# A change to a kernel

A Trainium2 kernel in raw Bass. Each change is traced through the code before it is run; then its result is given, and at the end why.

## The inputs

From the reference program:

~~~python
D_MODEL = 1024
BATCH = 1
SEQ = 256
DEPTH = 4
N_MIXERS = 3
N_CONV_LAYERS = (DEPTH + 2) // 3
N_POOL_LAYERS = (DEPTH + 1) // 3
N_ATTN_LAYERS = DEPTH // 3
CONV_WIDTH = 3
POOL_WINDOWS = (2, 4, 8, 16)
N_POOL_GROUPS = len(POOL_WINDOWS)
POOL_GROUP_CH = D_MODEL // N_POOL_GROUPS
HEAD_DIM = 128
N_HEADS = D_MODEL // (2 * HEAD_DIM)
Q_BLOCK = 128
NUM_BUCKETS = 32
MAX_DISTANCE = 128
D_FF = ((8 * D_MODEL // 3 + 255) // 256) * 256
EPS = 1e-6
DEPTH_2 = 2
D_MIX = D_MODEL
ATT_HEAD_DIM = 64
ATT_WIDTH = D_MIX // 2
ATT_HEADS = ATT_WIDTH // ATT_HEAD_DIM
DILATED_GROUPS = ((128, 1), (512, 4), (2048, 16))
ROPE_THETA = 500000.0
ROPE_DIM = ATT_HEAD_DIM // 4
MLSTM_WIDTH = D_MIX - ATT_WIDTH
MLSTM_HEADS = 4
MLSTM_HEAD_DIM = MLSTM_WIDTH // MLSTM_HEADS
MLSTM_CHUNK = 64
CONV_WIDTH_2 = 5
N_GATES = 4
IN_WIDTH = 3 * ATT_WIDTH + 4 * MLSTM_WIDTH + N_GATES * MLSTM_HEADS
D_FF_2 = ((8 * D_MODEL // 3 + 127) // 128) * 128
N_NORMS = 6
NORM_EPS = 1e-6
NEG_BIG = -1e30
def setup_inputs(seed=0):
    out = dict(first_inputs(seed))
    for name, value in second_inputs(seed + 1).items():
        if name != "x":
            out[name + "_2"] = value
    return out
def setup_inputs(seed=0):
    import zlib
    import numpy as np
    out = dict(_drawn_inputs(seed))
    spreads = {}
    factors = {'conv_b_2': 8.0}
    for name, (base, spread) in spreads.items():
        noise = np.random.default_rng([zlib.crc32(name.encode()), seed]).standard_normal(out[name].shape)
        drawn = base * np.exp(spread * noise) if base else spread * noise
        out[name] = __import__('jax').numpy.asarray(drawn.astype(out[name].dtype))
    for name, factor in factors.items():
        out[name] = (out[name] * factor).astype(out[name].dtype)
    return out
~~~

## The kernel

This version passes the check below. Parts that the changes do not touch are left out, as marked.

~~~python
from contextlib import ExitStack
import numpy as np
import concourse.bass as bass
from concourse import mybir
F32 = mybir.dt.float32
F32R = mybir.dt.float32r
ALU = mybir.AluOpType
ACT = mybir.ActivationFunctionType
AX = mybir.AxisListType
P = 128
S = 256
H = S // P
D = 1024
KC = D // P
FF = 2816
W = 256
UNIT = KC * W
EPS = 1e-6
LO_RING = 6
HI_RING = 4
H_BUFFERS = 3
CONV_FIRST = (0, 3, 7, 10)
FFN_STEPS = FF // W
LAMBDA_INIT = 0.8 - 0.6 * float(np.exp(-0.3 * 2))
BIG = 2.0 ** 99
NB = 32
# ... lines 27 to 32 stand in the diff
    t["ident"] = np.eye(P)
    t["tri"] = np.stack([i[:, None] <= i[None, :], i[:, None] >= i[None, :], np.ones((P, P), bool)], 1)
# ... lines 35 to 41 stand in the diff
    angle = np.arange(S, dtype=np.float32)[:, None] * freq[None, :]
    cos, sin = np.cos(angle).astype(np.float32), np.sin(angle).astype(np.float32)
    c, s, rot = np.ones((P, S)), np.zeros((P, S)), np.zeros((P, P))
    for m in range(P):
        d = m % 64
        if d < 2 * half:
            c[m], s[m] = cos[:, d % half], sin[:, d % half]
            if d < half:
                rot[m + half, m] = -1
            else:
                rot[m - half, m] = 1
    t["rotary"] = np.stack([c * 0.125, s * 0.125, c, s], 1)
    t["rot"] = rot
    q = (np.arange(H)[None, :, None] * P + i[:, None, None])
    k = np.arange(S)[None, None, :]
    count = (abs(q - k) <= 64) * 1.0 + ((q - k) % 4 == 0) + ((q - k) % 16 == 0)
    t["count"] = count
    t["none"] = np.where(count > 0, 0.0, -BIG)
    tt = np.arange(S)
    windows = np.zeros((4, S, S), np.float32)
    for g, w in enumerate((2, 4, 8, 16)):
        lo, hi = np.maximum(tt - w // 2, 0), np.minimum(tt + w - 1 - w // 2, S - 1)
        inside = (tt[:, None] >= lo[None, :]) & (tt[:, None] <= hi[None, :])
        windows[g] = inside * (np.float32(1) / (hi - lo + 1).astype(np.float32))[None, :] - np.eye(S)
    t["windows"] = windows.reshape(4, H, P, S).transpose(2, 1, 0, 3)
    rel = np.arange(2 * S) - (S - 1)
    n = abs(rel)
    large = 8 + (np.log(np.maximum(n, 1).astype(np.float32) / 8) / np.float32(np.log(16)) * 8).astype(np.int32)
    bucket = np.where(rel > 0, 16, 0) + np.where(n < 8, n, np.minimum(large, 15))
    hot = np.zeros((P, 2 * S))
    hot[bucket, np.arange(2 * S)] = 1
    t["bucket"] = hot
    at, cols, parts = {}, 0, []
    for name, a in t.items():
        a = np.asarray(a, np.float32).reshape(P, -1)
        at[name] = (cols, a.shape[1])
        cols += a.shape[1]
        parts.append(a)
# ... lines 80 to 108 left out
    loads, slots, before, last = [], [], [], [None] * (HI_RING + 1)
# ... lines 110 to 132 left out
def build(nc, a, tab_at, tables, out, only=None):
# ... lines 134 to 154 left out
    with ctx:
        def sb(name, shape, dt=F32, scope=ctx):
            return scope.enter_context(nc.sbuf_tensor(name, shape, dt))
# ... lines 158 to 196 left out
            pool_y = sb("pool_y", [P, H, D], scope=g)
            sb("below_windows", [P, D], scope=g)
            windows = sb("windows", [P, H, 4, S], scope=g)
            pool_scale = sb("pool_scale", [P, D], scope=g)
        with ExitStack() as g:
            qT = sb("qT", [P, KC, S], scope=g)
            kT = sb("kT", [P, KC, S], scope=g)
            v_tok = sb("v_tok", [P, H, D], scope=g)
            bias = sb("bias", [P, 4, H, S], scope=g)
            probs = [sb(f"probs{i}", [P, H, S], scope=g) for i in range(4)]
            aT = [sb(f"aT{i}", [P, 2, S], scope=g) for i in range(2)]
            subln = sb("subln", [P, W], scope=g)
            lam_in = sb("lam_in", [P, 4, P], scope=g)
            lam_prod = sb("lam_prod", [P, P], scope=g)
            lam_prod2 = sb("lam_prod2", [P, P], scope=g)
            lam = sb("lam", [P, 6], scope=g)
            neg_max = sb("neg_max", [P, 4, H], scope=g)
            exp_sum = sb("exp_sum", [P, 4, H], scope=g)
            coef = sb("coef", [P, 2, 2, H], scope=g)
            o_sum = sb("o_sum", [P, 2, H], scope=g)
            o_mean = sb("o_mean", [P, 2, H], scope=g)
            o_rstd = sb("o_rstd", [P, 2, H], scope=g)
        with ExitStack() as g:
            mqk = sb("mqk", [P, 8, S], scope=g)
            v_ext = sb("v_ext", [P, H, 4, 130], scope=g)
            out_gate = sb("out_gate", [P, H, 512], scope=g)
            aqk = sb("aqk", [P, 8, S], scope=g)
            av = sb("av", [P, H, 512], scope=g)
            cbuf = [sb(f"cbuf{i}", [P, 2, S + 4], scope=g) for i in range(2)]
            conv_tmp = sb("conv_tmp", [P, 2, S], scope=g)
            heads_out = sb("heads_out", [P, 4, S], scope=g)
            rope = [heads_out[:, 2 * i:2 * i + 2, :] for i in range(2)]
            rope_c = sb("rope_c", [P, 2, S], scope=g)
            rope_s = sb("rope_s", [P, 2, S], scope=g)
            cell_gain = sb("cell_gain", [P, 512], scope=g)
            rotary = sb("rotary", [P, 4, S], scope=g)
            rot = sb("rot", [P, P], scope=g)
# ... lines 234 to 240 stand in the diff
            wg_hi = sb("wg_hi", [P, KC, 16], F32R, g)
            wg_lo = sb("wg_lo", [P, KC, 16], F32R, g)
            gbias = sb("gbias", [P, 16], scope=g)
            gates = sb("gates", [P, H, 2, 2, 4], scope=g)
            f_abs = sb("f_abs", [P, H, 2, 4], scope=g)
            f_exp = sb("f_exp", [P, H, 2, 4], scope=g)
            f_ln = sb("f_ln", [P, H, 2, 4], scope=g)
            logf = sb("logf", [P, H, 2, 4], scope=g)
# ... lines 249 to 256 stand in the diff
            wmat = [sb(f"wmat{i}", [P, S + P], scope=g) for i in range(2)]
            den = sb("den", [P, 2, H], scope=g)
            den_max = sb("den_max", [P, 2, H], scope=g)
            den_inv = sb("den_inv", [P, 2, H], scope=g)
            cell_sum = sb("cell_sum", [P, 8], scope=g)
            cell_mean = sb("cell_mean", [P, 8], scope=g)
            cell_rstd = sb("cell_rstd", [P, 8], scope=g)
            a_prob = [sb(f"a_prob{i}", [P, H, S], scope=g) for i in range(3)]
            run_src = a_prob[0][0:4, :, :]
            a_probT = [sb(f"a_probT{i}", [P, 2, S], scope=g) for i in range(2)]
            a_max = sb("a_max", [P, 3, H], scope=g)
            a_sum = sb("a_sum", [P, 3, H], scope=g)
            a_inv = sb("a_inv", [P, 3, H], scope=g)
        prod = h_full
        cell = Y[:, :, 0:512]
        cell_sq = Y[:, :, 512:D]
        psum = ctx.enter_context(nc.psum_tensor("psum", [P, 8, 512], F32))
        def bank(b):
            return psum[:, b, :]
        def pair(b):
            return psum[:, b, :].rearrange("p (c n) -> p c n", c=2)
        def acc(h):
            return psum[:, 2 * h:2 * h + 2, :].rearrange("p b n -> p (b n)")
        raw_loaded = [sem(f"raw_loaded{i}") for i in range(LO_RING)]
        hi_ready = sem("hi_ready")
        lo_ready = sem("lo_ready")
        unit_used = sem("unit_used")
        x_loaded = [sem(f"x_loaded{h}") for h in range(H)]
        gain_post_loaded = sem("gain_post_loaded")
        gain_pre_loaded = sem("gain_pre_loaded")
        ident_loaded = sem("ident_loaded")
        conv_rows_loaded = sem("conv_rows_loaded")
        bias_loaded = sem("bias_loaded")
        ss_ready = sem("ss_ready")
        rstd_ready = sem("rstd_ready")
        x_ready = sem("x_ready")
        xn_ready = sem("xn_ready")
# ... lines 294 to 332 left out
        run_split = sem("run_split")
# ... lines 334 to 341 left out
        dec_done = sem("dec_done")
# ... lines 343 to 351 left out
        def _(sp):
            def load(u, source):
                if u >= LO_RING:
                    sp.wait_ge(unit_used, u - LO_RING + 1)
                dst = raw[u % LO_RING][:].rearrange("p (c n) -> p c n", c=source.shape[1])
                sp.dma_start(dst, source).then_inc(raw_loaded[u % LO_RING], 16)
            def load_pair(u, sources, b, cols):
                sp.wait_ge(unit_used, u - LO_RING + 1)
                dst = raw[u % LO_RING][:].rearrange("p (c g n) -> p c g n", c=KC // 2, g=2)
                part = slice(b * KC // 2, (b + 1) * KC // 2)
                for g in range(2):
                    sp.dma_start(dst[:, :, g, :], sources[g][:, part, cols]).then_inc(raw_loaded[u % LO_RING], 16)
# ... lines 364 to 368 left out
            load(0, chunks(a["conv_w_in"][0])[:, :, D:D + W])
# ... lines 370 to 375 left out
            for st in stages:
                u = st["u0"]
                if st["kind"] == "ffn":
# ... lines 379 to 383 left out
                    for v in sorted(units):
                        i, part = units[v]
                        cols = slice(i * W, (i + 1) * W)
                        if part < 2:
                            load_pair(v, (w_gate, w_up), part, cols)
                        else:
                            load(v, chunks(w_down[cols, :]))
                elif st["kind"] == "conv":
                    ia = st["layer"] // 3
                    w_in, w_out = chunks(a["conv_w_in"][ia]), a["conv_w_out"][ia]
                    for i in range(D // W):
                        for part in (1, 2, 0):
                            c0 = part * D + i * W
                            if u:
                                load(u, w_in[:, :, c0:c0 + W])
                            u += 1
                        if i == 1:
                            load(u, chunks(w_out[0:W, :]))
                            u += 1
                    for i in range(1, D // W):
                        load(u + i - 1, chunks(w_out[i * W:(i + 1) * W, :]))
                elif st["kind"] == "pool":
                    load(u, chunks(a["pool_w"][0].rearrange("g c d -> (g c) d")))
                elif st["kind"] == "attn":
                    w_in, w_out = chunks(a["attn_w_qkv"][0]), a["attn_w_o"][0]
                    for i, (part, c) in enumerate(ATTN_UNITS):
                        c0 = ATTN_PARTS[part] + c * W
                        load(u + i, w_in[:, :, c0:c0 + W])
                    for i in range(4):
                        load(u + 12 + i, chunks(w_out[i * W:(i + 1) * W, :]))
                else:
                    w_in, w_out = chunks(a["mix_w_in_2"][st["layer"]]), a["mix_w_out_2"][st["layer"]]
                    for i, (part, c) in enumerate(MIX_UNITS):
                        c0 = MIX_PARTS[part] + c * W
                        load(u + i, w_in[:, :, c0:c0 + W])
                    for i in range(4):
                        load(u + 14 + i, chunks(w_out[i * W:(i + 1) * W, :]))
# ... lines 421 to 425 left out
        def _(pe):
            seen = Seen()
            def three(dst, l_hi, l_lo, r_hi, r_lo, first, last, loose=False):
                pe.matmul(dst, l_hi, r_hi, start=first, stop=False, skip_group_check=loose)
                pe.matmul(dst, l_hi, r_lo, start=False, stop=False, skip_group_check=loose)
                return pe.matmul(dst, l_lo, r_hi, start=False, stop=last, skip_group_check=loose)
# ... lines 432 to 434 left out
            def feature_unit(u, b):
                hi, lo = unit_there(u, KC)
                for c in range(2):
                    cols = slice(c * P, (c + 1) * P)
                    for k in range(KC):
                        mm = three(pair(b)[:, c, :], hi[:, k, cols], lo[:, k, cols],
                                   xT_hi[:, k, :], xT_lo[:, k, :], k == 0, k == KC - 1)
                mm.then_inc(unit_used, 1)
            def token_half(u, b, h, rows_come=False):
                hi, lo = unit_there(u, KC)
                rows = slice(h * P, (h + 1) * P)
                for k in range(KC):
                    if rows_come and k % 4 == 0:
                        pe.wait_ge(xt_ready, seen.next(xt_ready))
                    mm = three(pair(b)[:, h, :], xT_hi[:, k, rows], xT_lo[:, k, rows],
                               hi[:, k, :], lo[:, k, :], k == 0, k == KC - 1)
                return mm
            def feature_half(u, b, c):
                hi, lo = unit_there(u, KC)
                cols = slice(c * P, (c + 1) * P)
                for k in range(KC):
                    mm = three(pair(b)[:, c, :], hi[:, k, cols], lo[:, k, cols],
# ... lines 457 to 476 left out
            def out_half(u, x_hi, x_lo, h, first, last, between=None):
                hi, lo = unit_there(u, 2)
                rows = slice(h * P, (h + 1) * P)
                for half in range(2):
                    cols = slice(half * 512, (half + 1) * 512)
                    for k in range(2):
                        mm = three(bank(2 * h + half), x_hi[:, k, rows], x_lo[:, k, rows],
                                   hi[:, k, cols], lo[:, k, cols], first and k == 0, last and k == 1,
# ... lines 485 to 493 left out
            def transpose_rows(h, banks=(0, 1)):
                for b in banks:
                    pe.wait_ge(xn_ready, seen.next(xn_ready))
                    for j in range(4):
                        k = 4 * b + j
                        mm = pe.transpose(bank(2 * h + b)[:, j * P:(j + 1) * P],
# ... lines 500 to 518 left out
            def ffn(u):
                def part(i, b, h, rows_come=False):
                    v = block_units(u, i)[b]
                    hi, lo = unit_there(v, KC // 2)
                    if rows_come:
                        pe.wait_ge(xt_ready, seen.next(xt_ready))
                    rows = slice(h * P, (h + 1) * P)
                    for n in range(KC // 2):
                        k = b * KC // 2 + n
                        mm = three(bank(4 + 2 * (i % 2) + h), xT_hi[:, k, rows], xT_lo[:, k, rows],
                                   hi[:, n, :], lo[:, n, :], k == 0, k == KC - 1)
# ... lines 530 to 594 left out
            def pool(u):
# ... lines 596 to 598 left out
                for g in range(4):
                    for c in range(2):
                        f = slice((2 * g + c) * P, (2 * g + c + 1) * P)
# ... lines 602 to 605 left out
                hi, lo = unit_there(u, KC)
                for h in range(H):
                    rows = slice(h * P, (h + 1) * P)
                    for g in range(4):
                        if h == 0:
                            pe.wait_ge(xt_ready, seen.next(xt_ready))
                        for k in range(2):
                            c = 2 * g + k
                            mm = three(acc(h)[:, g * W:(g + 1) * W], xT_hi[:, c, rows], xT_lo[:, c, rows],
                                       hi[:, c, :], lo[:, c, :], k == 0, k == 1)
# ... lines 616 to 689 left out
            def mix(u):
                b_in, b_rope, b_at, b_head, b_num = (seen.now(s) for s in (in_read, rope_done, at_ready, head_ready,
                                                                          num_read))
                def gate_half(h):
                    if h == 0:
                        pe.wait_ge(wg_ready, seen.next(wg_ready))
                    G = bank(7)[:, 0:32].rearrange("p (h n) -> p h n", h=H)
                    rows = slice(h * P, (h + 1) * P)
# ... lines 698 to 700 left out
                    if h:
                        mm.then_inc(g_done, 1)
                first_units(u, 4, 2, gate_half)
                def running_sums():
                    pe.wait_ge(g_step, seen.next(g_step))
                    C = bank(6)[:, 0:16].rearrange("p (h d n) -> p h d n", h=H, d=2)
                    for h, d in ((0, 0), (1, 0), (0, 1), (1, 1)):
                        whole = (h == 1) if d == 0 else (h == 0)
                        mm = pe.matmul(C[:, h, d, :], tri[:, d, :], logf[:, h, d, :], start=True, stop=not whole)
                        if whole:
                            mm = pe.matmul(C[:, h, d, :], tri[:, 2, :], logf[:, 1 - h, d, :],
                                           start=False, stop=True)
                    mm.then_inc(g_done, 1)
                def source_rows():
                    pe.wait_ge(g_step, seen.next(g_step))
                    for d in range(2):
                        for h in range(H):
                            mm = pe.transpose(bank(2)[0:4, d * S + h * P:d * S + (h + 1) * P],
                                              src[:, h, d, :], ident[:])
                    mm.then_inc(g_done, 1)
                def maxima_columns():
                    pe.wait_ge(g_step, seen.next(g_step))
                    C = bank(6)[:, 16:32].rearrange("p (h d n) -> p h d n", h=H, d=2)
                    for d in range(2):
                        for h in range(H):
                            mm = pe.transpose(C[:, h, d, :], run_max[:, d, h * P:(h + 1) * P], ident[0:4, 0:4])
                    mm.then_inc(g_done, 1)
                def rotate(n):
                    pe.wait_ge(in_read, b_in + n + 3)
                    if n >= 2:
                        pe.wait_ge(rope_done, b_rope + n - 1)
                    pe.matmul(bank((3, 7)[n % 2]), rot[:], rope[n % 2].rearrange("p c n -> p (c n)"),
                              start=True, stop=True).then_inc(rope_rot, 1)
                def exponents(n):
                    hd, d = n // 2, n % 2
                    if n:
                        pe.wait_ge(dec_ready, seen.next(dec_ready))
# ... lines 738 to 755 stand in the diff
                    for s in range(2):
                        mm = pe.matmul(pair(6)[:, s, :], mqk[:, 4 + hd, s * P:(s + 1) * P],
                                       mqk[:, hd, :], start=True, stop=True)
                    mm.then_inc(kq_done, 1)
                def sums(n):
                    hd, d = n // 2, n % 2
                    pe.wait_ge(w_ready, seen.next(w_ready))
                    if n:
                        pe.wait_ge(num_read, b_num + n)
                    if n == 4:
                        pe.wait_ge(in_read, b_in + 12)
                    full, part = (0, 1) if d == 0 else (1, 0)
                    for h in range(H):
                        dst = bank(3 if n < 7 else 7)[:, h * 130:h * 130 + 130]
                        two = h == (1 if d == 0 else 0)
                        mm = pe.matmul(dst, wmat[n % 2][:, h * P:(h + 1) * P], v_ext[:, full, hd, :],
                                       start=True, stop=not two)
                        if two:
                            mm = pe.matmul(dst, wmat[n % 2][:, S:S + P], v_ext[:, part, hd, :],
                                           start=False, stop=True)
                    mm.then_inc(num_done, 1)
                def head_logits(hd):
                    if hd:
                        pe.wait_ge(lg_read, seen.next(lg_read))
                    if hd % 4 == 0:
                        pe.wait_ge(rope_done, b_rope + 2 + hd // 2)
                    r = slice(64 * (hd % 2), 64 * (hd % 2) + 64)
                    for h in range(H):
                        mm = pe.matmul(pair(0)[:, h, :], aqk[r, hd // 2, h * P:(h + 1) * P],
                                       aqk[r, 4 + hd // 2, :], start=True, stop=True)
                    mm.then_inc(lg_done, 1)
                def turn_weights(hd):
                    pe.wait_ge(a_ready, seen.next(a_ready))
                    if hd:
                        pe.wait_ge(at_ready, b_at + hd)
                    if hd == 7:
                        pe.wait_ge(in_read, b_in + 13)
# ... lines 793 to 866 left out
            pe.transpose(bank(7)[:, 0:P], rows_a[:], ident[:])
            pe.transpose(bank(7)[:, P:P + 16], rows_b[:], ident[0:16, 0:16]).then_inc(start_done, 1)
            for st in stages:
                {"ffn": ffn, "conv": conv, "pool": pool, "attn": attn, "mix": mix}[st["kind"]](st["u0"])
                if st["n"] == 0:
                    pe.wait_ge(bias_loaded, seen.next(bias_loaded, 16 * 2))
                    pe.matmul(bank(7)[0:4, :], relb[:], hot[:], start=True, stop=True).then_inc(start_done, 1)
        @block.scalar
        def _(act):
# ... lines 876 to 891 left out
            def load_gain(dst, st, which, loaded):
                g = norm_gain(st, which).rearrange("(a n) -> a n", a=1)
                act.dma_start(dst[:], g.broadcast_to([P, D])).then_inc(loaded, 16)
# ... lines 895 to 900 left out
            def transposed(h):
                for b in range(2):
                    act.wait_ge(xnT_done, seen.next(xnT_done))
                    copy(xT_hi[:, 4 * b:4 * b + 4, h * P:(h + 1) * P],
                         bank(2 * h + b).rearrange("p (k n) -> p k n", k=4)).then_inc(xt_hi, 1)
            def ffn(st):
# ... lines 907 to 909 left out
                for i in range(FFN_STEPS):
                    second = block_units(u, i)[1]
                    advance(min(second + 5, end + 2))
                    for h in range(H):
# ... lines 914 to 921 left out
                        act.activation(gate[:, h, :], bank(4 + 2 * (i % 2) + h)[:, 0:W], ACT.Silu,
# ... lines 923 to 1009 left out
            def mix(st):
# ... lines 1011 to 1021 left out
                def decays(n):
                    hd, d = n // 2, n % 2
                    act.wait_ge(dec_done, seen.next(dec_done))
# ... lines 1025 to 1027 left out
                    act.activation(decay[n % 2][:, 0:S], bank(7)[:, 0:S], ACT.Exp, scale=-1.0,
                                   bias=src[:, full, d, hd:hd + 1])
                    act.activation(decay[n % 2][:, S:S + P], bank(7)[:, S:S + P], ACT.Exp, scale=-1.0,
# ... lines 1031 to 1127 left out
            for st in stages:
# ... lines 1129 to 1133 left out
                for h in range(H):
                    for b in range(2):
# ... lines 1136 to 1143 left out
                        square_sum(bank(2 * h + b), h + 4 * b)
# ... lines 1145 to 1170 left out
        def _(dve):
            seen = Seen()
            cursor = [0]
            def link(ins):
                ins.then_inc(dve_step, 1)
                dve.wait_ge(dve_step, seen.next(dve_step))
            def f32(ap):
                return ap.bitcast(F32)
            def split(u):
                dve.wait_ge(hi_ready, u + 1)
                dve.tensor_tensor(w_lo[u % LO_RING][:], raw[u % LO_RING][:], f32(w_hi[hi_slot[u]][:]),
                                  ALU.subtract).then_inc(lo_ready, 1)
# ... lines 1183 to 1188 left out
            def scaled_rows(h):
                if h == 0:
                    dve.wait_ge(gain_pre_loaded, seen.next(gain_pre_loaded, 16))
                for b in range(2):
                    c = slice(b * 512, (b + 1) * 512)
                    dve.tensor_tensor(Y[:, h, c], X[:, h, c], gain_pre[:, c], ALU.mult).then_inc(xn_ready, 1)
            def normed_rows(h):
# ... lines 1196 to 1198 left out
                for b in range(2):
                    c = slice(b * 512, (b + 1) * 512)
                    dve.scalar_tensor_tensor(out=Y[:, h, c], in0=X[:, h, c], scalar=rstd[:, 2 + h:3 + h],
                                             in1=gain_pre[:, c], op0=ALU.mult, op1=ALU.mult).then_inc(xn_ready, 1)
            def transposed(h):
                for b in range(2):
                    dve.wait_ge(xt_hi, seen.next(xt_hi))
                    cols = slice(h * P, (h + 1) * P)
                    dve.tensor_tensor(xT_lo[:, 4 * b:4 * b + 4, cols],
                                      bank(2 * h + b).rearrange("p (k n) -> p k n", k=4),
                                      f32(xT_hi[:, 4 * b:4 * b + 4, cols]), ALU.subtract).then_inc(xt_ready, 1)
            def low_of_h(i, source):
                dve.wait_ge(hh_ready, seen.next(hh_ready))
                i %= H_BUFFERS
                dve.tensor_tensor(h_lo[i][:], source, f32(h_hi[i][:]), ALU.subtract).then_inc(h_ready, 1)
            def ffn(st):
                u = st["u0"]
                end = u + COUNT["ffn"]
                for i in range(FFN_STEPS):
                    second = block_units(u, i)[1]
                    advance(min(second + 5, end + 2))
                    for h in range(H):
                        dve.wait_ge(gate_ready, seen.next(gate_ready))
                        dve.scalar_tensor_tensor(out=prod[:, h, :], in0=bank(4 + 2 * (i % 2) + h)[:, W:2 * W],
# ... lines 1223 to 1227 left out
            def depthwise(dst, other, source, taps, width, k0, t0=0):
                for t in range(t0, width):
                    to = dst if (width - 1 - t) % 2 == 0 else other
                    frm = other if to is dst else dst
                    for c in range(2):
# ... lines 1233 to 1236 left out
                        else:
                            ins = dve.scalar_tensor_tensor(out=to[:, c, :], in0=x, scalar=tap, in1=frm[:, c, :],
                                                           op0=ALU.mult, op1=ALU.add)
                    if t < width - 1:
                        link(ins)
                return ins
            def conv(st):
# ... lines 1244 to 1248 left out
                for i in range(D // W):
# ... lines 1250 to 1259 left out
                    link(depthwise(conv_a, conv_b, u_pad, taps, 3, 2 * i))
# ... lines 1261 to 1264 left out
            def pool(st):
                advance(st["u0"] + 3)
                dve.wait_ge(mixer_loaded, seen.next(mixer_loaded, 16 * 2))
                for g in range(4):
                    dve.wait_ge(xt_hi, seen.next(xt_hi))
                    c = slice(2 * g, 2 * g + 2)
                    dve.tensor_tensor(xT_lo[:, c, :], pair(4 + g), f32(xT_hi[:, c, :]),
                                      ALU.subtract).then_inc(xt_ready, 1)
            def attn(st):
# ... lines 1274 to 1281 left out
                link(dve.tensor_tensor(lam[:, 4:5], lam[:, 2:3], lam[:, 3:4], ALU.subtract))
                link(dve.tensor_scalar(lam[:, 5:6], lam[:, 4:5], -1.0, -LAMBDA_INIT, ALU.mult, ALU.add))
                def logits(p):
# ... lines 1285 to 1288 left out
                    ins = dve.tensor_tensor(b[:], pair(6 + p % 2), bias[:, p // 2, :, :], ALU.add)
# ... lines 1290 to 1292 left out
                def weights(hd):
                    dve.wait_ge(ex_ready, seen.next(ex_ready, 2))
                    p, e = (2 * hd) % 4, (2 * hd + 1) % 4
                    link(dve.reciprocal(coef[:, hd % 2, :, :], exp_sum[:, p:p + 2, :]))
                    link(dve.tensor_scalar(coef[:, hd % 2, 1, :], coef[:, hd % 2, 1, :], lam[:, 5:6], None, ALU.mult))
# ... lines 1298 to 1300 left out
                    link(ins)
                    for h in range(H):
                        ins = dve.scalar_tensor_tensor(out=probs[p][:, h, :], in0=probs[p][:, h, :],
# ... lines 1304 to 1306 left out
                def output(hd):
                    dve.wait_ge(ors_ready, seen.next(ors_ready))
                    for h in range(H):
                        ins = dve.scalar_tensor_tensor(out=Y[:, h, hd * W:(hd + 1) * W],
# ... lines 1311 to 1314 left out
                def low_part(hd):
                    dve.wait_ge(xt_hi, seen.next(xt_hi))
                    c = slice(2 * hd, 2 * hd + 2)
                    dve.tensor_tensor(xT_lo[:, c, :], pair(4 + hd % 2), f32(xT_hi[:, c, :]),
                                      ALU.subtract).then_inc(xt_ready, 1)
# ... lines 1320 to 1332 left out
                logits(6)
                logits(7)
                weights(3)
                advance(u + 15)
                low_part(2)
                advance(u + 16)
                output(3)
                advance(u + 17)
                low_part(3)
                seen.skip(at_done, 2)
            def gate_weights():
                dve.wait_ge(mixer_loaded, seen.next(mixer_loaded, 16 * MIX_LOADS))
                link(dve.tensor_copy(wg_hi[:], wg[:]))
                dve.tensor_tensor(wg_lo[:], wg[:], f32(wg_hi[:]), ALU.subtract).then_inc(wg_ready, 1)
            def mix(st):
                u = st["u0"]
                c0 = CONV_ROWS + st["layer"] * 5 * KC
                b_in, b_rope, b_g, b_step = (seen.now(s) for s in (in_read, rope_done, g_act, g_step))
                scale_k = float(P) ** -0.5
                def taps(t, k):
                    return small[:, c0 + t * KC + k:c0 + t * KC + k + 1]
                def logs():
                    dve.wait_ge(g_done, seen.next(g_done))
                    for h in range(H):
                        ins = dve.tensor_tensor(gates[:, h].rearrange("p d k n -> p (d k n)"),
                                                bank(7)[:, 16 * h:16 * h + 16], gbias[:], ALU.add)
                    link(ins)
                    f_pre = gates[:, :, :, 1, :]
                    dve.scalar_tensor_tensor(out=f_abs[:], in0=f_pre, scalar=-1.0, in1=f_pre, op0=ALU.mult,
                                             op1=ALU.max).then_inc(g_in, 1)
                    dve.wait_ge(g_act, seen.next(g_act))
                    dve.tensor_scalar(f_exp[:], f_exp[:], 1.0, None, ALU.add).then_inc(g_in, 1)
                    link(dve.tensor_scalar(f_abs[:], f_pre, 0.0, None, ALU.min))
                    dve.wait_ge(g_act, seen.next(g_act))
                    dve.tensor_tensor(logf[:], f_abs[:], f_ln[:], ALU.subtract).then_inc(g_step, 1)
                def sources():
                    dve.wait_ge(g_done, seen.next(g_done))
                    link(dve.tensor_copy(cum[:], bank(6)[:, 0:16].rearrange("p (h d n) -> p h d n", h=H, d=2)))
# ... lines 1371 to 1376 stand in the diff
                    backwards = [bass.AP(t, 2 * S - 1, [[2 * S, 4], [-1, S]]) for t in (run_max, a_prob[0])]
                    dve.tensor_tensor_scan(backwards[0], backwards[1], backwards[1], -3e38,
# ... lines 1379 to 1386 stand in the diff
                                      ALU.add).then_inc(g_in, 1)
                def q_or_k_conv(j):
                    n = MIX_CONVS[j]
                    dve.wait_ge(tap_done, seen.next(tap_done))
                    if j:
                        dve.wait_ge(conv_sum, seen.next(conv_sum))
                    depthwise(mqk[:, 2 * n:2 * n + 2, :], conv_tmp, cbuf[j % 2], taps, 5, 2 * n,
                              t0=1).then_inc(conv_sum, 1)
                def rotary_position(n):
                    dve.wait_ge(rope_rot, seen.next(rope_rot))
                    if n:
                        dve.wait_ge(rope_done, b_rope + n)
                    first = 0 if n % 2 == 0 else 2
                    k = 2 * (n // 2) + 4 * (n % 2)
                    for c in range(2):
                        dve.tensor_tensor(rope_s[:, c, :], bank((3, 7)[n % 2])[:, c * S:(c + 1) * S],
                                          rotary[:, first + 1, :], ALU.mult)
                    for c in range(2):
                        ins = dve.tensor_tensor(rope_c[:, c, :], rope[n % 2][:, c, :], rotary[:, first, :], ALU.mult)
                    link(ins)
                    dve.tensor_tensor(aqk[:, k:k + 2, :], rope_c[:], rope_s[:], ALU.add).then_inc(rope_done, 1)
                def weights(n):
                    hd, d = n // 2, n % 2
                    dve.wait_ge(dec_ready, seen.next(dec_ready))
                    if d == 0:
                        dve.wait_ge(kq_done, seen.next(kq_done))
                    b = pair(6)
                    full, part = (0, 1) if d == 0 else (1, 0)
                    other = slice(P, S) if d == 0 else slice(0, P)
                    dve.scalar_tensor_tensor(out=wmat[n % 2][:, 0:S], in0=b[:, full, :], scalar=scale_k,
                                             in1=decay[n % 2][:, 0:S], op0=ALU.mult, op1=ALU.mult)
                    dve.scalar_tensor_tensor(out=wmat[n % 2][:, S:S + P], in0=b[:, part, other], scalar=scale_k,
                                             in1=decay[n % 2][:, S:S + P], op0=ALU.mult,
                                             op1=ALU.mult).then_inc(w_ready, 1)
                def head_cell(n):
                    hd, d = n // 2, n % 2
                    dve.wait_ge(num_done, seen.next(num_done))
                    if n == 0:
                        dve.wait_ge(g_act, b_g + 3)
                    O = bank(3 if n < 7 else 7)[:, 0:260].rearrange("p (h n) -> p h n", h=H)
                    link(dve.tensor_tensor(den_max[:, d, :].unsqueeze(2), O[:, :, P:P + 1],
                                           floor[:, :, d, hd:hd + 1], ALU.max))
                    link(dve.scalar_tensor_tensor(out=den[:, d, :].unsqueeze(2), in0=O[:, :, P:P + 1], scalar=-1.0,
                                                  in1=den_max[:, d, :].unsqueeze(2), op0=ALU.mult, op1=ALU.max))
                    link(dve.reciprocal(den_inv[:, d, :], den[:, d, :]))
                    for h in range(H):
# ... lines 1433 to 1435 left out
                        else:
                            ins = dve.scalar_tensor_tensor(out=dst, in0=O[:, h, 0:P], scalar=den_inv[:, d, h:h + 1],
# ... lines 1438 to 1448 left out
                def attn_weights(hd):
# ... lines 1450 to 1454 left out
                    link(ins)
                    link(dve.reciprocal(a_inv[:, hd % 3, :], a_sum[:, hd % 3, :]))
# ... lines 1457 to 1459 left out
                def low_part(c, source):
                    dve.wait_ge(xt_hi, seen.next(xt_hi))
                    dve.tensor_tensor(xT_lo[:, c, :], source, f32(xT_hi[:, c, :]), ALU.subtract).then_inc(xt_ready, 1)
# ... lines 1463 to 1492 left out
                low_part(slice(0, 2), heads_out[:, 0:2, :])
                low_part(2, heads_out[:, 2, :])
                link(dve.tensor_tensor(cell_sq, cell, cell, ALU.mult))
# ... lines 1496 to 1500 left out
                for h in range(H):
                    ins = dve.tensor_tensor(out_gate[:, h, :], out_gate[:, h, :], cell_gain[:], ALU.mult)
                link(ins)
                dve.wait_ge(cell_scaled, seen.next(cell_scaled))
                for h in range(H):
                    for hd in range(4):
                        c = slice(hd * P, (hd + 1) * P)
                        ins = dve.scalar_tensor_tensor(out=cell[:, h, c], in0=cell[:, h, c],
# ... lines 1509 to 1512 left out
                for b in range(2):
                    low_part(slice(4 + 2 * b, 6 + 2 * b), pair(6 + b))
# ... lines 1515 to 1529 left out
            link(dve.tensor_copy(small[:], bank(7)[:, 0:SMALL]))
            transposed(1)
            for st in stages:
# ... lines 1533 to 1540 left out
                for h in range(H):
                    for b in range(2):
                        c = slice(b * 512, (b + 1) * 512)
                        if st["kind"] == "pool":
# ... lines 1545 to 1548 left out
                            dve.tensor_tensor(Y[:, h, c], bank(2 * h + b), pool_scale[:, c],
# ... lines 1550 to 1552 left out
                            ins = dve.tensor_tensor(pool_y[:, h, c], Y[:, h, c], gain_post[:, c], ALU.mult)
                        else:
                            dve.wait_ge(ss_ready, seen.next(ss_ready))
                            ins = dve.scalar_tensor_tensor(out=Y[:, h, c], in0=bank(2 * h + b),
                                                           scalar=0.5 if st["half"] else 1.0,
                                                           in1=gain_post[:, c], op0=ALU.mult, op1=ALU.mult)
                    link(ins)
                    if h == 1 and st["n"] == 0:
                        dve.wait_ge(start_done, seen.next(start_done))
                        dve.tensor_copy(bias_row[:], bank(7)[0:4, :]).then_inc(bias_copied, 1)
                    dve.wait_ge(rstd_ready, seen.next(rstd_ready))
                    scaled = pool_y if st["kind"] == "pool" else Y
                    for b in range(2):
                        c = slice(b * 512, (b + 1) * 512)
# ... lines 1567 to 1586 left out
        def _(pool):
            seen = Seen()
            def link(ins):
                ins.then_inc(pool_step, 1)
                pool.wait_ge(pool_step, seen.next(pool_step))
            def rstd_of(sums, means, dst, width, signal):
                link(pool.tensor_scalar(means, sums, 1.0 / width, EPS, ALU.mult, ALU.add))
                pool.tensor_tensor(dst, means, minus_half[:, 0:dst.shape[1]], ALU.pow).then_inc(signal, 1)
            def norm(col):
                pool.wait_ge(ss_ready, seen.next(ss_ready))
                link(pool.tensor_scalar(mean[:, col:col + 1], ssum[:, col:col + 1], EPS, None, ALU.add))
                pool.wait_ge(ss_ready, seen.next(ss_ready))
                link(pool.tensor_tensor(mean[:, col:col + 1], mean[:, col:col + 1],
                                        ssum[:, col + 4:col + 5], ALU.add))
                pool.tensor_tensor(rstd[:, col:col + 1], mean[:, col:col + 1], minus_half[:, 0:1],
                                   ALU.pow).then_inc(rstd_ready, 1)
            def row(ap, n):
                return ap.rearrange("(a n) -> a n", a=1).broadcast_to([P, n])
            def load(dst, source):
                pool.dma_start(dst, source).then_inc(mixer_loaded, 16)
            def table(name, rows=P):
                c0, n = tab_at[name]
                return tables[0:rows, c0:c0 + n]
            def set_margins(st):
                if st["kind"] == "conv":
                    pool.memset(u_pad[:, :, 0:1], 0.0)
                    pool.memset(u_pad[:, :, S + 1:S + 2], 0.0).then_inc(pads_ready, 1)
                elif st["kind"] == "mix":
                    for c in cbuf:
                        pool.memset(c[:, :, 0:2], 0.0)
                        pool.memset(c[:, :, S + 2:S + 4], 0.0)
                    pool.memset(v_ext[:, :, :, P:P + 2], 1.0).then_inc(pads_ready, 1)
            def load_constants(st):
                kind, l = st["kind"], st["layer"]
                if kind == "pool":
                    load(windows[:].rearrange("p h g n -> p (h g n)"), table("windows"))
                    load(pool_scale[:], row(a["pool_scale"][0], D))
                elif kind == "attn":
                    load(subln[:], row(a["attn_subln_g"][0], W))
                    for n, name in enumerate(("lambda_q1", "lambda_k1", "lambda_q2", "lambda_k2")):
                        load(lam_in[:, n, :], row(a[name][0], P))
                    for h in range(H):
                        load(bias[:, :, h, :], bass.AP(scratch.tensor, S - 1 - h * P,
                                                       [[2 * S, P], [P * (2 * S + 1), 4], [1, S]]))
                elif kind == "mix":
                    load(wg[:], chunks(a["mix_w_in_2"][l])[:, :, 3584:3600])
# ... lines 1633 to 1639 stand in the diff
                    load(count[:].rearrange("p a n -> p (a n)"), table("count"))
                    load(none[:].rearrange("p a n -> p (a n)"), table("none"))
                    load(cell_gain[:], row(a["mlstm_norm_gain_2"][l], 512))
            link(pool.memset(minus_half[:], -0.5))
            for h in range(H):
                norm(2 + h)
            set_margins(stages[0])
            pool.dma_start(hot[:], tables[0:NB, tab_at["bucket"][0]:tab_at["bucket"][0] + 2 * S]
                           ).then_inc(bias_loaded, 16)
            pool.dma_start(relb[:], a["rel_bias"]).then_inc(bias_loaded, 16)
            for st in stages:
                if st["kind"] == "attn":
                    for hd in range(4):
                        pool.wait_ge(osq_ready, seen.next(osq_ready))
                        rstd_of(o_sum[:, hd % 2, :], o_mean[:, hd % 2, :], o_rstd[:, hd % 2, :], W, ors_ready)
                elif st["kind"] == "mix":
                    pool.wait_ge(cell_ready, seen.next(cell_ready))
                    rstd_of(cell_sum[:], cell_mean[:], cell_rstd[:], P, cell_scaled)
                new = None if st is stages[-1] else stages[st["n"] + 1]
                order = (0, 1) if new is None else (0, 1, 2, 3) if new["kind"] == "ffn" else (0, 2, 1, 3)
                for col in order:
                    norm(col)
                    if col == 1 and new is not None:
                        set_margins(new)
                if new is not None:
                    if st["n"] == 0:
                        pool.wait_ge(bias_copied, seen.next(bias_copied))
                        pool.dma_start(bias_line, bias_row[:]).then_inc(line_stored, 16)
                        pool.wait_ge(line_stored, seen.next(line_stored, 16))
                        pool.dma_start(scratch[:, :, 0:2 * S],
                                       bias_line.unsqueeze(1).broadcast_to([4, P, 2 * S])
                                       ).then_inc(scratch_stored, 16)
                        pool.wait_ge(scratch_stored, seen.next(scratch_stored, 16))
                    if st["n"] + 2 < len(stages) and stages[st["n"] + 1]["kind"] == "ffn":
                        load_constants(stages[st["n"] + 2])
    return nc
_INS = ["x", "norm_g", "conv_w_in", "conv_w", "conv_w_out", "pool_w", "pool_scale", "attn_w_qkv", "attn_w_o",
        "lambda_q1", "lambda_k1", "lambda_q2", "lambda_k2", "attn_subln_g", "rel_bias", "ffn_w_gate", "ffn_w_up",
# ... lines 1678 to 1697 left out
~~~

## The check

Each version is built for the chip and then run in the instruction-level simulator with its race detector on. The run must end, and the outputs must be finite and agree with the reference within bounds. A version can fail by a data race, a semaphore race, a deadlock, NaN or inf, wrong values, a read of memory that it has not written, or a refusal by the build. The simulator fills memory that was never written with NaN and refuses most reads of bytes that still belong to an earlier tile.

## Change 1, to the kernel above

~~~diff
--- before.py
+++ after.py
@@ -27,6 +27,8 @@
 CONV_ROWS = 48
 CONV2_ROWS = 80
 SMALL = 144
+LOW_ROWS = 32
+RUN_ROWS = LOW_ROWS + 4
 def shape_tables():
     t = {}
     i = np.arange(P)
@@ -35,7 +37,7 @@
     t["late"] = np.stack([i[:, None] > i[None, :], i[:, None] < i[None, :]], 1) * BIG
     sel = np.zeros((P, 4, P))
     for h in range(4):
-        sel[h, h] = 1
+        sel[h, h] = sel[LOW_ROWS + h, h] = 1
     t["sel"] = sel
     half = 8
     freq = (np.float32(500000.0) ** (-np.arange(half, dtype=np.float32) / np.float32(half))).astype(np.float32)
@@ -234,7 +236,7 @@
             tri = sb("tri", [P, 3, P], scope=g)
             late = sb("late", [P, 2, P], F32R, g)
             ident_r = sb("ident_r", [P, P], F32R, g)
-            sel = sb("sel", [4, 4, P], F32R, g)
+            sel = sb("sel", [RUN_ROWS, 4, P], F32R, g)
             count = sb("count", [P, H, S], scope=g)
             none = sb("none", [P, H, S], scope=g)
             wg = sb("wg", [P, KC, 16], scope=g)
@@ -249,8 +251,8 @@
             cum = sb("cum", [P, H, 2, 4], scope=g)
             src = sb("src", [P, H, 2, 4], scope=g)
             run_max = sb("run_max", [4, 2, S], scope=g)
-            run_hi = sb("run_hi", [4, 2, S], F32R, g)
-            run_lo = sb("run_lo", [4, 2, S], F32R, g)
+            run_parts = sb("run_parts", [RUN_ROWS, 2, S + P], F32R, g)
+            sb("below_m_col", [4, P * 2], scope=g)
             m_col = sb("m_col", [P, H, 2, 4], scope=g)
             floor = sb("floor", [P, H, 2, 4], scope=g)
             decay = [sb(f"decay{i}", [P, S + P], scope=g) for i in range(2)]
@@ -738,18 +740,12 @@
                     else:
                         pe.wait_ge(rope_done, b_rope + 4)
                         pe.wait_ge(run_split, seen.next(run_split))
-                    b = bank(7)
-                    diag = slice(0, P) if d == 0 else slice(P, S)
-                    for cols, targets in ((slice(0, S), slice(0, S)),
-                                          (slice(S, S + P), slice(P, S) if d == 0 else slice(0, P))):
-                        late_cols = diag if cols.start == 0 else cols
-                        pe.matmul(b[:, cols], sel[:, hd, :], run_hi[:, d, targets], start=True, stop=False,
-                                  skip_group_check=True)
-                        pe.matmul(b[:, cols], sel[:, hd, :], run_lo[:, d, targets], start=False, stop=False,
-                                  skip_group_check=True)
-                        mm = pe.matmul(b[:, late_cols], ident_r[:], late[:, d, :], start=False, stop=True,
-                                       skip_group_check=True)
-                    mm.then_inc(dec_done, 1)
+                    b = bank(7)[:, 0:S + P]
+                    blocks = b.rearrange("p (c n) -> p c n", c=3)
+                    pe.matmul(b, sel[:, hd, :], run_parts[:, d, :], start=True, stop=False, skip_group_check=True)
+                    pe.matmul(blocks[:, 0::2, :] if d == 0 else blocks[:, 1:3, :], ident_r[:],
+                              late[:, d:d + 1, :].broadcast_to([P, 2, P]), start=False, stop=True,
+                              skip_group_check=True).then_inc(dec_done, 1)
                 def key_query(hd):
                     if hd % 2 == 0:
                         pe.wait_ge(conv_out, seen.next(conv_out, 2))
@@ -1371,6 +1367,7 @@
                     dve.tensor_tensor(src[:], gates[:, :, :, 0, :], cum[:], ALU.subtract).then_inc(g_step, 1)
                 def running_maxima():
                     dve.wait_ge(g_done, seen.next(g_done))
+                    dve.memset(run_parts[:], 0.0)
                     link(dve.tensor_copy(run_src.rearrange("p d n -> p (d n)"), bank(2)[0:4, :]))
                     dve.tensor_tensor_scan(run_max[:, 0, :], run_src[:, 0, :], run_src[:, 0, :], -3e38,
                                            ALU.max, ALU.max)
@@ -1379,8 +1376,13 @@
                                            ALU.max, ALU.max).then_inc(g_step, 1)
                 def split_maxima():
                     dve.wait_ge(g_step, b_step + 3)
-                    link(dve.tensor_copy(run_hi[:], run_max[:]))
-                    dve.tensor_tensor(run_lo[:], run_max[:], f32(run_hi[:]), ALU.subtract).then_inc(run_split, 1)
+                    again = run_max[:].rearrange("p d n -> p (d n)")[:, P:S + P].rearrange("p (d n) -> p d n", d=2)
+                    hi, lo = run_parts[0:4, :, :], run_parts[LOW_ROWS:RUN_ROWS, :, :]
+                    dve.tensor_copy(hi[:, :, 0:S], run_max[:])
+                    link(dve.tensor_copy(hi[:, :, S:S + P], again))
+                    dve.tensor_tensor(lo[:, :, 0:S], run_max[:], f32(hi[:, :, 0:S]), ALU.subtract)
+                    dve.tensor_tensor(lo[:, :, S:S + P], again, f32(hi[:, :, S:S + P]),
+                                      ALU.subtract).then_inc(run_split, 1)
                 def stabilisers():
                     dve.wait_ge(g_done, seen.next(g_done))
                     dve.tensor_tensor(m_col[:], cum[:], bank(6)[:, 16:32].rearrange("p (h d n) -> p h d n", h=H, d=2),
@@ -1633,7 +1635,7 @@
                     load(gbias[:], row(a["gate_bias_2"][l].rearrange("g h -> (g h)"), 16))
                     load(tri[:].rearrange("p a n -> p (a n)"), table("tri"))
                     load(late[:].rearrange("p a n -> p (a n)"), table("late"))
-                    load(sel[:].rearrange("p a n -> p (a n)"), table("sel", 4))
+                    load(sel[:].rearrange("p a n -> p (a n)"), table("sel", RUN_ROWS))
                     load(rotary[:].rearrange("p a n -> p (a n)"), table("rotary"))
                     load(rot[:], table("rot"))
                     load(ident_r[:], table("ident"))
~~~

### Trace

1. Hunks in order.
- Constants: `LOW_ROWS = 32`, `RUN_ROWS = 36`.
- Table: `sel` also gets 1 at `[32 + h, h]`.
- `sel` buffer: 4 to 36 partitions, `[36, 4, P]` F32R.
- `run_hi` and `run_lo` become `run_parts [36, 2, 384]` F32R, plus a spacer `below_m_col`.
- PE `exponents`: six matmuls into bank 7 become two; `dec_done` still rises once.
- `running_maxima`: a memset of `run_parts` is added.
- `split_maxima`: four DVE instructions now fill rows 0-3 and 32-35; `run_split` still rises once.
- Load of `sel`: 36 table rows; `mixer_loaded` count unchanged.

2. Space. The old pair took 2 × 2·256·4 = 4096 bytes per partition. `run_parts` takes 2·384·4 = 3072 and the spacer 256·4 = 1024, together 4096. `m_col` and everything after it keep their addresses. `sel` still takes 2048 bytes per partition, because an allocation reserves its bytes on all partitions.

3. Table rows. `sel` is built as `np.zeros((P, 4, P))`, so row 32+h exists. `sel[h, h] = sel[LOW_ROWS + h, h] = 1` sets the whole 128-wide vector. Rows 4-31 are zero. `table("sel", RUN_ROWS)` reads `tables[0:36, c0:c0+512]`, and the destination flattens to [36, 512]. Shapes agree, and all 36 rows are written before use.

4. Does the taller `sel` DMA hit live bytes on partitions 4-35? In its scope `sel` starts at 8192+4160+4096+8192+4096+4160+2048+4096+3·2048+4096+512+1536+1024+512 = 52864. The attention scope holds 4·8192 to 32768, probs to 40960, aT to 45056, subln to 46080, lam_in to 48128, products to 49152, and then small items of well under 1 KiB. It ends below 52864. The load is issued after the norms of the stage two before: `load_constants(stages[st["n"] + 2])` follows `for col in order: norm(col)`. Full-height neighbours such as `ident_r` and `count` are loaded in the same call. The conv scope's declarations are left out.

5. Contents of `run_parts`. `again` flattens `run_max` to [4, 512] and takes columns 128..383. Split by d, d=0 gives flat 128..255, which is run_max[0, 128:256]. d=1 gives flat 256..383, which is run_max[1, 0:128]. The old targets were `slice(P, S)` for d=0 and `slice(0, P)` for d=1. They match. Shapes are [4,2,256] and [4,2,128] on every side.

6. Could rows 4-31 bring NaN into the contraction? The matmul contracts 36 rows, and zero weights would not hide NaN. `dve.memset(run_parts[:], 0.0)` covers all 36 rows and 768 columns, and hi and lo then overwrite rows 0-3 and 32-35 over 0:S and S:S+P, which is all 384 columns per d. Every byte read is written and finite.

7. Is the memset ordered before its overwrites? It has no increment, but `link(dve.tensor_copy(run_src...))` comes next and waits for that later instruction's completion. The VectorE queue is strict FIFO, the memset's output is read by nobody in between, and `split_maxima` also waits for `g_step` at `b_step + 3`, completed by a later scan. The overwrite starts behind both.

8. Could the memset of the second mix layer overtake PE reads of the first? It sits behind `dve.wait_ge(g_done, ...)`, whose increment is on the new layer's PE transposes. The Trainium skill's TensorE page says MATMULs start and complete in program order, so the earlier layer's exponent matmuls have finished. In the first layer the same wait follows the earlier stages' completed norms.

9. Inside `split_maxima`: the copy to hi 0:S, then the linked copy to hi S:. The link waits on the second copy, and FIFO completion covers the first. The two subtracts then read hi and write lo; the second carries `run_split`. PE waits on `run_split` before the first exponent matmul, so hi, lo and the zeros are all behind it.

10. Is a DVE output at partition 32 with inputs at 0 legal? Both SBUF inputs, `run_max` and hi, start in quadrant 0, so this is not the two-quadrant input case. The output starts at a quadrant boundary and spans 4 partitions. By the skill's VectorE page a changed output quadrant only holds the instruction. The bitcast is same-size.

11. First matmul, hd=0, d=0: weights `sel[:, 0, :]` [36,128], moving `run_parts[:, 0, :]` [36,384], output bank 7 columns 0:384. That is 1536 bytes, under a 2 KiB bank. Each output row is 1·hi[hd] + 1·lo[hd], the same sum as the two old products. Both operands start at partition 0 and both are F32R.

12. Second matmul. `blocks` is [P,3,128]. For d=0, `0::2` picks blocks 0 and 2, columns 0:128 and 256:384; the old code added `late` on `diag` 0:128 and on 256:384. For d=1, `1:3` picks 128:256 and 256:384, again the old pair. The moving operand [P,1,128] broadcasts to [P,2,128], so 256 elements meet 256. Its zero step is along a free dimension. At n=7 (hd=3, d=1) only the `sel` slice changes.

13. Accumulation bits: the first matmul has `start=True`, which clears bank 7's bits and sets them on columns 0:384. The second, `start=False`, finds them set and adds. Block 1 (d=0) or block 0 (d=1) simply keeps its value. The old form cleared the bank midway, so losing that second start loses nothing needed.

14. Removed waits: none of the deleted matmuls carried one. For n≥1, `dec_ready` still precedes the overwrite of bank 7. ACT waits for `dec_done`, now on the last matmul, and reads 0:S and S:S+P. Counts stay at one per n.

15. Is a memset into an F32R tensor acceptable to the build as a matmul producer? Zero is exact in any rounding, and the destination dtype is F32R itself. SBUF start and 4-byte alignment are fine. The Trainium skill does not say whether memset takes this dtype, so a residual refusal risk stays.

16. Weighing: values, columns and semaphore counts carry over exactly. The riskiest access is the contraction over rows 4-31 of `run_parts`, closed by `dve.memset(run_parts[:], 0.0)` ahead of the linked copy. The remaining doubt is a build check on that memset or on the broadcast moving operand. The forecast is that the version will pass.

Verdict before the run: it passes the check (chance of passing: 86 in 100).

### Result

The version was refused by the build.

~~~text
AssertionError: memset: ap has dtype dt.float32r, which MEMSET cannot write (the compiler back end fails NEFF generation with NCC_IXCG864, an ISA check); memset a float32 bitcast of the access pattern instead, ap.bitcast(dt.float32), which fills it with the constant's float32 bits (a float32r matmul truncates the low 12 mantissa bits of whatever the tile holds)
  line 1166, in build: @block.vector
  line 1535, in _: {"ffn": ffn, "conv": conv, "pool": pool, "attn": attn, "mix": mix}[st["kind"]](st)
  line 1476, in mix: running_maxima()
  line 1370, in running_maxima: dve.memset(run_parts[:], 0.0)
~~~

## Trying a fix

Step 15 left this open: line 1370, `dve.memset(run_parts[:], 0.0)`, added by the change, gives MEMSET the dtype float32r of `run_parts`, which NCC_IXCG864 forbids. The repair needs zeros in the same bytes through a float32 view, so `f32` belongs at this one call; the other printed memsets all write float32 buffers.

~~~diff
--- before.py
+++ after.py
@@ -1368,5 +1368,5 @@
                 def running_maxima():
                     dve.wait_ge(g_done, seen.next(g_done))
-                    dve.memset(run_parts[:], 0.0)
+                    dve.memset(f32(run_parts[:]), 0.0)
                     link(dve.tensor_copy(run_src.rearrange("p d n -> p (d n)"), bank(2)[0:4, :]))
                     dve.tensor_tensor_scan(run_max[:, 0, :], run_src[:, 0, :], run_src[:, 0, :], -3e38,
~~~

The same-size view gives MEMSET a float32 output and still fills all 36 rows and 768 columns with zeros, which are exact as float32r. Instruction order, semaphore counts and space do not change. The refusal may have hidden an objection to the broadcast moving operand or to the two-block output of the second matmul in `exponents`, or a conflict of the early memset with left-out lines. These look unlikely, so a pass is expected. Chance of passing: 87 in 100.

The patched version passed the check.

The run confirms that the float32 view cures the fault: the build accepts it, and the second matmul of `exponents`, whose broadcast moving operand and two-block output the forecast doubted, passes the check (the patched version was not run on a chip). No wait is added and nothing of the change is given up. "the other printed memsets all write float32 buffers" is shown only for `cbuf` and `v_ext`; the declarations of `u_pad` and `minus_half` are left out, so that part is a guess.

## Why change 1 failed

The deciding rule comes from the message: it judges the dtype of the access pattern that MEMSET writes, whatever the value. It does not bar every VectorE write to F32R, since `dve.tensor_copy(wg_hi[:], wg[:])` is in the passing kernel. Before the change `run_hi` and `run_lo` had only the 4 rows that `split_maxima` fills, so no zero fill of an F32R tile was needed.

On a chip. The build refuses this version, so no program exists and nothing reaches a chip.

The trace in hindsight. Step 15 failed. It asked the deciding question, whether a memset may write an F32R tensor, and then let the doubt pass as "a residual refusal risk". Its support, "Zero is exact in any rounding, and the destination dtype is F32R itself", concerns the value stored and the match with the tile; the builder judges whether the instruction can write that dtype.

The printed code gave a warning. The memsets of `v_ext` and `cbuf` target tiles declared with the F32 default, none is seen on a tile declared F32R, and the helper `f32` stood ready in the same block as the new call. That contrast is a clue; the rule itself appears only in the message.

Steps 6 and 7 looked at the coverage and order of this memset, not at its operand dtype, and step 16 named the contraction as the riskiest access although the fill instruction was the untested form. The recounted figures hold: 4096 bytes in step 2, offset 52864 in step 4, and 1536 bytes in step 11. The broadcast operand doubted in step 16 was no fault, as the patched version keeps it and passes.

To carry over. When a change adds a memset on a tile declared float32r, check the dtype of the access pattern given to it: the build refuses float32r there, even for 0.0, and accepts a float32 bitcast of the same bytes. A copy that writes float32r elsewhere in the kernel does not show that a memset may.
